# A change to a kernel

A Trainium2 kernel in raw Bass. Each change is traced through the code before it is run; then its result is given, and at the end why.

## The inputs

From the reference program:

~~~python
D_MODEL = 1024
BATCH = 1
SEQ = 256
DEPTH = 2
DEC_BATCH = 8
DEC_SEQ = 1
PAST_LEN = 2048
PAGE_SIZE = 128
GLA_HEADS = 4
GLA_DK = D_MODEL // 2 // GLA_HEADS
GLA_DV = D_MODEL // GLA_HEADS
GLA_RANK = 16
GLA_NORMALIZER = 16.0
GLA_CHUNK = 64
ATT_HEADS = 16
ATT_KV_HEADS = 4
ATT_DH = D_MODEL // ATT_HEADS
IDX_HEADS = 8
IDX_DH = 64
TOPK_MAX = 256
ATT_QBLK = 32
N_BUCKETS = 32
MAX_DISTANCE = 128
N_EXPERTS = 64
TOP_K = 8
N_GROUPS = 8
TOPK_GROUPS = 4
EXPERT_FF = 256
SHARED_FF = 256
ROUTE_SCALE = 2.5
MOE_BLK = 128
EPS = 1e-6
N_GLA_LAYERS = (DEPTH + 1) // 2
N_DSA_LAYERS = DEPTH // 2
kernel_name = 'gla_dsa_moe_hybrid_step'
~~~

The reference program's inputs, by name, type and shape:

~~~text
x_prompt: float32 [1, 256, 1024]
x_sample: float32 [8, 1, 1024]
c_prompt: float32 [1, 1024]
c_sample: float32 [8, 1024]
state_gla: float32 [1, 8, 4, 128, 256]
cache_k: float32 [1, 160, 128, 4, 64]
cache_v: float32 [1, 160, 128, 4, 64]
cache_idx_k: float32 [1, 160, 128, 64]
page_table: int32 [8, 16]
rel_bias: float32 [32, 16]
w_ada: float32 [2, 1024, 6144]
b_ada: float32 [2, 6144]
norm_mix: float32 [2, 1024]
norm_ffn: float32 [2, 1024]
norm_final: float32 [1024]
gla_w_in: float32 [1, 1024, 3088]
gla_w_g2: float32 [1, 16, 512]
gla_b_g2: float32 [1, 512]
gla_gnorm: float32 [1, 256]
gla_w_out: float32 [1, 1024, 1024]
dsa_w_in: float32 [1, 1024, 2120]
dsa_idx_ln_g: float32 [1, 64]
dsa_idx_ln_b: float32 [1, 64]
dsa_w_out: float32 [1, 1024, 1024]
moe_w_router: float32 [2, 1024, 64]
moe_router_bias: float32 [2, 64]
moe_w_gate: float32 [2, 64, 1024, 256]
moe_w_up: float32 [2, 64, 1024, 256]
moe_w_down: float32 [2, 64, 256, 1024]
shared_w_gate: float32 [2, 1024, 256]
shared_w_up: float32 [2, 1024, 256]
shared_w_down: float32 [2, 256, 1024]
~~~

## The kernel

This version passes the check below. Parts that the changes do not touch are left out, as marked.

~~~python
from contextlib import ExitStack
import math
import numpy as np
import concourse.bass as bass
from concourse import mybir
from concourse.bass import IndirectOffsetOnAxis, ds
F32 = mybir.dt.float32
BF16 = mybir.dt.bfloat16
I32 = mybir.dt.int32
U32 = mybir.dt.uint32
ALU = mybir.AluOpType
ACT = mybir.ActivationFunctionType
# ... lines 13 to 15 left out
KT = D // P
SEQ, DEC = 256, 8
TOK = SEQ + DEC
TP = 3 * P
TT = 3
GH, GDK, GDV, CH = 4, 128, 256, 64
NE, TOPK, NG, TOPG, FF = 64, 8, 8, 4, 256
# ... lines 23 to 38 left out
for _name, _w in (("ident", 128), ("tri", 128), ("gmask", 128), ("slot", 64), ("fold", 9), ("gtri", 64),
                  ("valid", 3), ("pcol", 1), ("jcol", 1), ("iota", NOV), ("scanm", 256),
                  ("m16", 128), ("rev", 128), ("expand", 128), ("cau", 128), ("row", 1), ("kvsel", 4), ("ones", 1), ("ones1024", 128),
# ... lines 42 to 55 left out
def constants():
    c = {k: np.zeros((P, w), np.float32) for k, (_, w) in CONST.items()}
    p, f = np.arange(P)[:, None], np.arange(P)[None, :]
    c["ident"][:] = p == f
# ... lines 60 to 79 left out
    c["ones1024"][:] = 1 / 1024
# ... lines 81 to 118 left out
def build(nc, ins, outs):
    ctx = ExitStack()
    with ctx:
# ... lines 122 to 124 left out
        def S(name):
            if name not in sems:
                sems[name] = ctx.enter_context(nc.semaphore(name))
            return sems[name]
# ... lines 129 to 143 left out
        PS = ctx.enter_context(nc.psum_tensor("PS", [P, 8, 512], F32))
        cst = sb("cst", [P, NCONST])
        K = {k: cst[:, o:o + w] for k, (o, w) in CONST.items()}
        ring = sb("ring", [P, WS, 3, THIRD])
        xT = sb("xT", [P, KT, TOK])
        hT = sb("hT", [P, KT, TP])
# ... lines 150 to 185 left out
        def bank(i, n=512):
# ... lines 187 to 219 left out
        def item_ready(eng, item):
            s, n = item
            eng.wait_ge(S(f"slot_loaded{s}"), 48 * n)
# ... lines 223 to 242 left out
        it_ada = [plan(3), None]
        it_gla = []
        for n_ada in (2, 2, 1, 0):
            it_gla += plan(1)
            it_ada[0] += plan(n_ada)
        it_gout = plan(2)
        it_sh = [plan(1)[0], None]
        after = [(it_sh[0][0] + i) % WS for i in range(1, WS)]
        it_ada[1] = plan(4, at=after)
# ... lines 252 to 258 left out
        it_ada[1] += plan(4, at=[sa, sd, sb_, sc_])
# ... lines 260 to 298 left out
        def pe_setup():
            pe.wait_ge(S("setup_in"), N_SETUP)
            pe.wait_ge(S("c_silu"), 1)
            for k in range(KT):
                m = pe.transpose(PS[:, 0, 16 * k:16 * k + 9], crow2[0:9, k * P:(k + 1) * P], K["ident"][0:9, 0:9])
            m = pe.transpose(PS[:, 1, 0:48], vrow[0:48, :], K["ident"][0:48, 0:48])
            pe.wait_ge(S("page_rep"), 1)
            pe.transpose(PS[:, 1, 160:168], ptx[0:DEC, :], K["ident"][0:DEC, 0:DEC])
            m = pe.transpose(PS[:, 1, 64:160], brow[0:96, :], K["ident"][0:96, 0:96])
            m.then_inc(S("front_pe"), 1)
            pe.wait_ge(S("x_in"), 48)
            for t in range(TT):
                n = P if t < 2 else DEC
                for half in range(2):
                    for k in range(4):
                        m = pe.transpose(PS[:, 2 + 2 * t + half, k * P:k * P + n],
                                         xrow[0:n, t, (4 * half + k) * P:(4 * half + k + 1) * P], K["ident"][0:n, 0:n])
# ... lines 316 to 320 left out
        def dve_setup():
            dv(dve.memset(cT[:], 0.0))
            dv(dve.memset(hT[:], 0.0))
# ... lines 324 to 349 left out
        def sp_ada(l, items=range(8)):
            for i in items:
                if l and i >= 4:
                    load_wide(it_ada[l][i], ins["w_ada"][l], 768 * i)
                else:
                    load_item(it_ada[l][i], [ada_src(l, 3 * i + t) for t in range(3)])
        def sp_ada_head():
            s, _ = it_ada[0][2]
            for t in range(2):
                sp.dma_start(ring[:, s, t, :], ada_src(0, 6 + t)[:, 0, :]).then_inc(S(f"slot_loaded{s}"), 16)
        def sp_ada_head_last():
            s, _ = it_ada[0][2]
            sp.wait_ge(S(f"slot_loaded{s}"), 32)
            sp.dma_start(ring[:, s, 2, :], ada_src(0, 8)[:, 0, :]).then_inc(S(f"slot_loaded{s}"), 16)
        def pe_ada_sum(l, i, banks, thirds=range(3), used=True):
            item = it_ada[l][i]
            s, _ = item
            for t in thirds:
                u, _, width, ks = ada_third(l, 3 * i + t)
                w = ring[:, s, t, :].rearrange("p (k n) -> p k n", n=width)
                q = width // 4
                for kk, k in enumerate(ks):
                    for g in range(4):
                        m = pe.matmul(PS[32 * g:32 * g + 32, banks[u], 0:q], cT[:, k, :], w[:, kk, q * g:q * g + q],
                                      start=(k == 0), stop=(k == KT - 1), skip_group_check=True)
                if ks[-1] == KT - 1 and t < 2:
                    m.then_inc(S("front_pe"), 1)
            if used:
                m.then_inc(S(f"slot_used{s}"), 1)
        def pe_ada_turn(u, b):
            pe.wait_ge(S("mod_rows"), u + 1)
            if u:
                pe.wait_ge(S("mod_T"), u)
            n, c0 = (2, 512) if u == 4 else (4, 0)
            for j in range(n):
                m = pe.transpose(PS[:, b, P * j:P * j + P], mrow[:, c0 + P * j:c0 + P * j + P], K["ident"])
            m.then_inc(S("mod_fold"), 1)
        ADA_SUMS = {0: 8, 1: 9, 3: 10}
        def act_ada_sum(u, b):
# ... lines 389 to 391 left out
            else:
                item = it_ada[l][(t0 + n) // 3 - 1]
# ... lines 394 to 400 left out
        def dve_ada_unit(u, b):
            l, _, _, c0, width = ADA_UNITS[u]
            n, f0 = width // 512, c0 // P
            dve.wait_ge(S("mod_fold"), u + 1)
            dve.tensor_tensor(modT2[:, l, f0:f0 + 4 * n, :].rearrange("p (g j) c -> p j g c", j=n),
                              PS[:, b, 0:P * n].rearrange("p (j g c) -> p j g c", j=n, g=4)[:, :, :, 0:9],
                              bc(bT[:, 48 * l + f0:48 * l + f0 + 4 * n].rearrange("p (g j) -> p j g", j=n), 3, 9), ALU.add).then_inc(S("mod_T"), 1)
        def late_rows(i):
            if i < 6:
                return kvt[:, 0:3]
            if i < 7:
                return hT[:, 4:7, 0:2 * P]
            return ring[:, it_ada[1][7][0], 0, 0:768].rearrange("p (a n) -> p a n", a=3)
        def pe_late_rows(i, b, b2=None):
            s, _ = it_ada[1][i]
            item_ready(pe, it_ada[1][i])
            for t in range(3):
                for kk in range(2):
                    for g in range(4):
                        m = pe.matmul(PS[32 * g:32 * g + 32, (b2 or b + 1) if t == 2 else b, 256 * (t % 2):256 * (t % 2) + 256],
                                      cT[:, 2 * g + kk, :], wide(s)[:, 2 * g + kk, 256 * t:256 * t + 256],
                                      start=(kk == 0), stop=(kk == 1), skip_group_check=True)
# ... lines 423 to 431 left out
        def pe_late_fold(i, b, c0):
            s, _ = it_ada[1][i]
            pe.wait_ge(S("mod_rows"), i + 2)
            for j in range(6):
                m = pe.matmul(PS[:, b, c0 + 16 * j:c0 + 16 * j + 9], late_rows(i)[:, j // 2, P * (j % 2):P * (j % 2) + P], K["fold"],
                              start=True, stop=True)
            m.then_inc(S("mod_fold"), 1)
            if i == 7:
                pe.wait_ge(S("mod_fold"), 9)
                pe.sem_inc(S(f"slot_used{s}"), 1)
        def dve_late(i, b, c0):
            dve.wait_ge(S("mod_fold"), i + 2)
            dve.tensor_tensor(modT2[:, 1, 6 * i:6 * i + 6, :], PS[:, b, c0:c0 + 96].rearrange("p (k c) -> p k c", c=16)[:, :, 0:9],
                              bc(bT[:, 48 + 6 * i:54 + 6 * i], 2, 9), ALU.add).then_inc(S("mod_T"), 1)
        norm_sq = arena[:, 0:KT * TOK].rearrange("p (k t) -> p k t", k=KT)
        XSQ = [0, 1, 9, 25, 33]
        COLS = [slice(0, P), slice(P, TOK)]
        def act_norm(n, sqbuf, b, between=None):
            if n % 2:
                for k in range(KT):
                    act.wait_ge(S("mix_added"), 8 * ((n - 1) // 2) + k + 1)
                    act.activation(sqbuf[:, k, :], xT[:, k, :], ACT.Square).then_inc(S("x_sq"), 1)
            elif n:
                for h in range(2):
                    for k in range(KT):
                        act.wait_ge(S("ffn_added"), 16 * (n // 2 - 1) + 8 * h + k + 1)
                        act.activation(sqbuf[:, k, COLS[h]], xT[:, k, COLS[h]], ACT.Square).then_inc(S("x_sq"), 1)
                for h in range(2):
                    act.wait_ge(S("x_ms"), n + (n // 2 - 1) + h + 1)
                    act.activation(rstd[:, COLS[h]], PS[:, b + h, COLS[h]], ACT.Sqrt, bias=K["eps"]).then_inc(S("x_rms"), 1)
                return
            else:
                act.wait_ge(S("x_new"), n + 1)
                act.activation(sqbuf[:], xT[:], ACT.Square).then_inc(S("x_sq"), 1)
            if between is not None:
                between()
            act.wait_ge(S("x_ms"), n + n // 2 + 1)
            act.activation(rstd[:], PS[:, b, 0:TOK], ACT.Sqrt, bias=K["eps"]).then_inc(S("x_rms"), 1)
        def pe_norm(n, sqbuf, b):
            if n:
                for h in range(2):
                    for k in range(KT):
                        pe.wait_ge(S("x_sq"), XSQ[n] + 8 * h + max(k, 3 * (1 - h)) + 1)
                        m = pe.matmul(PS[:, b + h, COLS[h]], K["ones1024"], sqbuf[:, k, COLS[h]], start=(k == 0), stop=(k == KT - 1))
                    m.then_inc(S("x_ms"), 1)
                return
            for k in range(KT):
                pe.wait_ge(S("x_sq"), XSQ[n] + (k + 1 if n else 1))
                m = pe.matmul(PS[:, b, 0:TOK], K["ones1024"], sqbuf[:, k, :], start=(k == 0), stop=(k == KT - 1))
            m.then_inc(S("x_ms"), 1)
        def pe_warm(n):
            for _ in range(n):
# ... lines 484 to 490 stand in the diff
            if n % 2 == 0 and n:
                for h in range(2):
                    dve.wait_ge(S("x_rms"), n + (n // 2 - 1) + h + 1)
                    ins_ = dve.reciprocal(rstd[:, COLS[h]], rstd[:, COLS[h]])
                dv(ins_)
                return
            dve.wait_ge(S("x_rms"), n + n // 2 + 1)
            dv(dve.reciprocal(rstd[:], rstd[:]))
        def dve_rms_all(n):
            dve_rms(n)
            dv(dve.tensor_tensor(hT[:, :, 0:TOK], xT[:], bc(rstd[:], 1, KT), ALU.mult))
        def dve_mod_scale(l, part):
            modT = modT2[:, l]
            scale = modT[:, 24 * part + 8:24 * part + 16, :]
            v0 = (VROW["ffn"] if part else VROW["mix"]) + 8 * l
            dv(dve.tensor_scalar(modA[:], scale, 1.0, None, ALU.add))
            dv(dve.tensor_tensor(modA[:], modA[:], bc(vT[:, v0:v0 + 8], 2, 9), ALU.mult))
        def dve_modulate(l, part):
            shift = modT2[:, l, 24 * part:24 * part + 8, :]
            dv(dve.tensor_tensor(hT[:, :, SEQ:TOK], hT[:, :, SEQ:TOK], modA[:, :, 1:9], ALU.mult))
            dve.tensor_tensor(hT[:, :, SEQ:TOK], hT[:, :, SEQ:TOK], shift[:, :, 1:9], ALU.add)
            for k in range(KT):
                dve.tensor_scalar(hT[:, k, 0:SEQ], hT[:, k, 0:SEQ], modA[:, k, 0:1], shift[:, k, 0:1],
                                  ALU.mult, ALU.add).then_inc(S("h_ready"), 1)
        def dve_norm(n, l, part, b):
            shift = modT2[:, l, 24 * part:24 * part + 8, :]
            tail = hT[:, :, SEQ:TOK]
            def scaled(k):
                return dve.scalar_tensor_tensor(out=hT[:, k, 0:SEQ], in0=xT[:, k, 0:SEQ], scalar=modA[:, k, 0:1],
# ... lines 520 to 529 left out
        def act_shift(n, l, part):
            shift = modT2[:, l, 24 * part:24 * part + 8, :]
            for k in range(KT):
                act.wait_ge(S("h_scaled"), KT * (n - 1) + k + 1)
                act.activation(hT[:, k, 0:SEQ], hT[:, k, 0:SEQ], ACT.Identity, bias=shift[:, k, 0:1]).then_inc(S("h_ready"), 1)
# ... lines 535 to 557 left out
        on = [ring[:, it_gout[0][0], 2, D * T:D * T + D] for T in range(2)] + [hT.rearrange("p k t -> p (k t)")[:, 2 * D:2 * D + GDV]]
# ... lines 559 to 581 left out
        def pe_gla():
            pe.wait_ge(S("small_in"), 32)
            for k in range(KT):
                pe_chunk(0, k)
                m = pe.matmul(PS[0:16, 0, 0:TOK], wg1[:, k, :], hT[:, k, 0:TOK], start=(k == 0), stop=(k == KT - 1))
# ... lines 587 to 591 left out
            pe.wait_ge(S("mod_T"), 1)
            for m_ in range(24):
                item = it_gla[m_ // 6]
                if m_ % 6 == 0:
                    item_ready(pe, item)
# ... lines 597 to 604 left out
                for k in range(KT):
                    m = pe.matmul(PS[:, b, 0:TOK], w8_[:, k, (m_ % 6) * P:(m_ % 6 + 1) * P], hT[:, k, 0:TOK],
# ... lines 607 to 611 left out
                if m_ == 1:
                    pe.wait_ge(S("softplus"), 1)
                    item_ready(pe, it_ada[0][2])
                    pe_ada_sum(0, 2, GLA_SUM, (2,))
                if m_ in (3, 5, 9, 11, 13):
                    i = {3: 3, 5: 4, 9: 5, 11: 6, 13: 7}[m_]
                    if i == 6:
                        pe_ada_turn(1, 6)
                    item_ready(pe, it_ada[0][i])
                    pe_ada_sum(0, i, GLA_SUM)
                if m_ == 15:
                    pe_ada_turn(2, 6)
                    pe.wait_ge(S("mod_T"), 3)
# ... lines 625 to 629 left out
        def pe_gla_core(step):
            if step == 0:
                for T in range(2):
                    for j in range(8):
                        m = pe.transpose(PS[:, 2 + 2 * T + j // 4, (j % 4) * P:(j % 4 + 1) * P], pT[:, 8 + j, T * P:(T + 1) * P], K["ident"])
                    m.then_inc(S("gla_pe"), 1)
                for h in range(GH):
                    q = slice(64 * (h % 2), 64 * (h % 2) + DEC)
                    pe.matmul(PS[q, 6, (h // 2) * P:(h // 2 + 1) * P], pT[:, 4 + h, SEQ:TOK], K["ident"], start=True, stop=True)
                    for v in range(2):
                        m = pe.matmul(PS[q, 7, (h // 2) * GDV + v * P:(h // 2) * GDV + (v + 1) * P], pT[:, 8 + 2 * h + v, SEQ:TOK], K["ident"], start=True, stop=True)
                m.then_inc(S("gla_pe"), 1)
            elif step == 1:
                pe.wait_ge(S("gla_dve"), GD["v_tok"] + 2)
                for T in range(2):
                    for h in range(GH):
                        m = pe.transpose(PS[:, 4 + T, h * P:(h + 1) * P], kd[:, h, T * P:(T + 1) * P], K["ident"])
# ... lines 647 to 679 left out
        def pe_within(T):
            b0 = 2 if T else 6
            for h in range(GH):
                m = pe.matmul(PS[:, b0 + h // 2, (h % 2) * GDV:(h % 2 + 1) * GDV], attS[:, T, h, :], vtok[:, T, h * GDV:(h + 1) * GDV],
                              start=(h % 2 == 0), stop=False, skip_group_check=True)
        def pe_across(c):
# ... lines 686 to 688 left out
            for h in range(GH):
                m = pe.matmul(PS[q, b0 + h // 2, (h % 2) * GDV:(h % 2 + 1) * GDV], qb[:, h, c * CH:(c + 1) * CH], Sst[(c - 1) % 2][:, h, :],
                              start=False, stop=True, skip_group_check=True)
            m.then_inc(S("across"), 1)
        def pe_gla_rest():
            pe_outer(3)
            pe.wait_ge(S("proj_act"), 8)
            for h in range(GH):
                pe.matmul(PS[32 * h:32 * h + 32, 0, 0:GDV], K["expand"][64:P, 0:32], cst[64:P, 0:GDV], start=True, stop=False, skip_group_check=True)
# ... lines 698 to 710 left out
            pe_warm(3)
            pe.wait_ge(S("on_ready"), 3)
            for v in range(2):
                m = pe.transpose(PS[:, 1, v * P:(v + 1) * P], on[2][:, v * P:(v + 1) * P], K["ident"])
# ... lines 715 to 723 left out
        def pe_sample_o(b):
            pe.wait_ge(S("sstate"), b + 1)
            for h in range(GH):
                m = pe.matmul(PS[32 * h:32 * h + DEC, 0, 0:GDV], qm[:, h, b, :], sbuf[b % NS][:, h, :], start=False, stop=(b == DEC - 1),
                              skip_group_check=True)
            m.then_inc(S("so"), 1)
        def pe_turn_on(T, half, b, ready):
# ... lines 731 to 733 left out
            for j in range(4):
                m = pe.transpose(PS[:, b, j * P:(j + 1) * P], on[T][:, (4 * half + j) * P:(4 * half + j + 1) * P], K["ident"])
            m.then_inc(S("on_turned"), 1)
        def pe_out_proj(items, src, n):
            for k in range(KT):
                item = items[k // 4]
                if k % 4 == 0:
                    item_ready(pe, item)
# ... lines 742 to 744 left out
                for kk in range(KT):
                    m = pe.matmul(PS[:, 4 + k % 4, 0:TOK], w3[:, kk, (k % 2) * P:(k % 2 + 1) * P], src[:, kk, :],
                                  start=(kk == 0), stop=(kk == KT - 1))
# ... lines 748 to 755 left out
        def dve_out_proj(n):
            if n == 0:
                dve.memset(hT[:, :, TOK:TP], 0.0)
            dve.wait_ge(S("mod_T"), 8 if n else 3)
# ... lines 760 to 765 left out
        def dve_gla():
# ... lines 767 to 769 left out
            for m_ in range(16):
# ... lines 771 to 787 left out
                if m_ == 12:
# ... lines 789 to 795 left out
                    dve_ada_unit(1, 6)
            dve_ada_unit(2, 6)
# ... lines 798 to 879 left out
        def act_gla():
# ... lines 881 to 883 left out
            for h in range(GH):
                ins_ = act.activation(Lg[:, h, :], PS[:, 4 + h, 0:TOK], ACT.Exp, bias=nb[:, h:h + 1], scale=-1.0)
            ac(ins_)
            act.activation(Lg, Lg, ACT.Ln, bias=K["ones"][:, 0:1], scale=1.0).then_inc(S("softplus"), 1)
            act.wait_ge(S("softplus"), 1)
            act.activation(eg, Lg[:, :, SEQ:TOK], ACT.Exp, scale=-1 / 16)
            act.wait_ge(S("gla_dve"), GD["dL"] + 1)
            act.activation(qe, dL, ACT.Exp, scale=-1 / 16).then_inc(S("exps"), 1)
            act.activation(ke, dL, ACT.Exp, scale=1 / 16).then_inc(S("exps"), 1)
            act.wait_ge(S("gla_dve"), GD["dE"] + 1)
            act.activation(dL, dL, ACT.Exp, scale=1 / 16).then_inc(S("exps"), 1)
            act.activation(cL, cL, ACT.Exp, scale=-1 / 16).then_inc(S("exps"), 1)
# ... lines 896 to 902 left out
            for T in range(TT):
# ... lines 904 to 906 left out
                if T < 2:
# ... lines 908 to 911 left out
                    act.activation(oms[:, 0:GH], oms[:, 0:GH], ACT.Sqrt, bias=K["eps"], scale=1 / GDV).then_inc(S("o_rms"), 1)
                else:
                    act.wait_ge(S("so"), DEC)
                    ac(act.activation(on[2], PS[:, 0, 0:GDV], ACT.Square, accum_out=oms[:, 0:1]))
                    act.activation(oms[:, 0:1], oms[:, 0:1], ACT.Sqrt, bias=K["eps"], scale=1 / GDV).then_inc(S("o_rms"), 1)
# ... lines 917 to 985 left out
        eT = arena[:, 0:TP]
        accS = xgT[0].rearrange("p k c -> p (k c)")[0:104, 0:256]
        wr = mrow[:, 0:KT * NE].rearrange("p (k e) -> p k e", k=KT)
        rb = mrow[:, 512:512 + NE]
        hrow_d = [nc.dram_tensor(f"h_rows{l}", (TOK, D), F32, kind="Internal").ap() for l in range(2)]
        PER = dict(route_w=32, logits=1, hrow_T=3, hrow_sb=3, route_exp=1, sh_gu=1, mask=1, place=1,
                   sh_h=1, nch=1, base=1, places=1, QR_T=1, OV=1,
                   over_T=1, sh_silu=1, hrow_out=48, acc=1, lists=7, sel=7, sel_used=7, sh_acc=1)
# ... lines 994 to 1009 left out
        def sp_router(l):
# ... lines 1011 to 1014 left out
            sp.dma_start(wr, ins["moe_w_router"][l].rearrange("(k p) e -> p k e", p=P)).then_inc(S("route_w"), 16)
# ... lines 1016 to 1024 left out
        def sp_experts(l):
# ... lines 1026 to 1030 left out
            sp.wait_ge(S("lists"), PER["lists"] * l + 7)
# ... lines 1032 to 1037 left out
                    load_expert(it_ex[l][u][0], e, l, M(l, f"over_loaded{u}"))
            sp.wait_ge(M(l, "y"), n2 * 2 + NE)
        def route_pe(eng, l, name):
            eng.wait_ge(S("route_pe"), PER["route_pe"] * l + RP[name] + 1)
        def route_dve(eng, l, name):
            eng.wait_ge(S("route_dve"), PER["route_dve"] * l + RD[name] + 1)
        NEXT_SUM = {3: 0, 4: 2}
        def pe_route(l):
# ... lines 1046 to 1056 stand in the diff
                for half in range(2):
                    for k in range(4):
                        m = pe.transpose(PS[0:n, 1 + 2 * T + half, k * P:(k + 1) * P], hT[:, 4 * half + k, T * P:T * P + n], K["ident"])
# ... lines 1060 to 1066 stand in the diff
            m.then_inc(S("route_pe"), 1)
            turn_h(1)
            turn_h(2)
            s = it_sh[l][0]
            wd2 = ring[:, s, 2, :].rearrange("p (k n) -> p k n", k=2)
            def shared_in(t, j, ks=range(KT)):
                for k in ks:
# ... lines 1074 to 1091 stand in the diff
                    m = pe.matmul(PS[:, 1, T * NE:(T + 1) * NE], (triB if T2 == T else onesB)[:], Mb[:, T2, :], start=(T2 == 0), stop=(T2 == T))
# ... lines 1093 to 1115 stand in the diff
            m = pe.matmul(PS[0:NE, 5, 480:481], K["tri"][0:NE, 0:NE], nch[0:NE, :], start=True, stop=True)
            m.then_inc(S("route_pe"), 1)
            route_dve(pe, l, "sh_h")
            for T in range(TT):
                m = pe.transpose(PS[0:NE, 6, T * P:(T + 1) * P], Qall[:, T, 0:NE], K["ident"])
                m = pe.transpose(PS[0:NE, 7, T * P:(T + 1) * P], Rall[:, T, 0:NE], K["ident"])
# ... lines 1122 to 1135 stand in the diff
            m.then_inc(S("sh_acc"), 1)
            pe.wait_ge(S("sh_acc"), PER["sh_acc"] * l + 1)
            pe.sem_inc(S(f"slot_used{s}"), 1)
            route_dve(pe, l, "OV")
        def pe_over(l):
            for T in range(TT):
                m = pe.matmul(PS[:, 6, T * NOV:(T + 1) * NOV], QT[0:NE, T, :], OV[0:NE, :], start=True, stop=False)
                m = pe.matmul(PS[:, 6, T * NOV:(T + 1) * NOV], K["ones1024"][0:NE, :], OVc[0:NE, :], start=False, stop=True)
                m = pe.matmul(PS[:, 6, 128 + T * NOV:128 + (T + 1) * NOV], RT[0:NE, T, :], OV[0:NE, :], start=True, stop=True)
            m = pe.matmul(PS[0:1, 6, 256:256 + NOV], K["pcol"][0:NE, :], OV[0:NE, :], start=True, stop=True)
            m = pe.matmul(PS[0:1, 6, 304:305], K["ones"][0:NE, :], nch[0:NE, :], start=True, stop=True)
            m.then_inc(S("route_pe"), 1)
        LIST_IN = {0: 1, 1: 2, 2: 3, 4: 4, 5: 5, 7: 6}
        LIST_COL = {1: 256, 3: 326, 4: 396}
# ... lines 1150 to 1153 left out
        def pe_between(l, n):
# ... lines 1155 to 1160 left out
            else:
                if n in (2, 4):
                    pe.wait_ge(S("lists"), PER["lists"] * l + LIST_IN[n])
                pe_lists(l, LIST_IN[n])
        def pe_bank6(l, n):
            if n == 4:
                pe.wait_ge(S("over_sb"), l + 1)
            elif n in (2, 6, 8):
                pe.wait_ge(S("lists"), PER["lists"] * l + LIST_IN[n - 1] + 1)
        def pe_lists(l, i):
            pe.wait_ge(S("sel"), PER["sel"] * l + i + 1)
            for m2 in range(7 * i, 7 * i + 7):
                for T in range(TT):
                    m = pe.matmul(list_at(i)[:, 10 * (m2 - 7 * i):10 * (m2 - 7 * i) + 10].rearrange("p (b c) -> p b c", c=5), Sel[:, T, m2 - 7 * i, :],
                                  MV[:, 2 * m2:2 * m2 + 2, T, :], start=(T == 0 and i not in LIST_COL), stop=(T == TT - 1), skip_group_check=True)
            m.then_inc(S("sel_used"), 1)
        def pe_turn_half(l, m, src, nth, half):
# ... lines 1178 to 1182 left out
            for k in range(4):
                ins_ = pe.transpose(PS[:, 6, k * P:(k + 1) * P], xv[:, 4 * half + k, :], K["ident"])
            ins_.then_inc(M(l, "tx"), 1)
        def pe_add(oh, rows, parts):
            for c in parts:
                T, j = c // 2, c % 2
                for y in rows:
                    if c < 4:
                        ins_ = pe.matmul(PS[:, c, :], oh[:, T * P:(T + 1) * P], y[:, 512 * j:512 * j + 512],
                                         start=False, stop=True, skip_group_check=True)
                        continue
                    for j in range(4):
                        ins_ = pe.matmul(PS[32 * j:32 * j + DEC, 4, 0:256], oh[:, SEQ:TOK], y[:, 256 * j:256 * j + 256],
                                         start=False, stop=True, skip_group_check=True)
            return ins_
        def pe_add_pair(l, m, par, parts):
# ... lines 1199 to 1203 left out
            if 4 in parts and isinstance(m, int) and m < 4:
                pe.wait_ge(S("lists"), PER["lists"] * l + (2, 4, 5, 6)[m])
# ... lines 1206 to 1208 left out
        def pe_body(l, i, n, h2, u, s, wsem, wval, over):
# ... lines 1210 to 1220 left out
            for k in range(KT):
                for half in range(2):
                    m = pe.matmul(PS[64 * half:64 * half + 64, 5, 0:256].rearrange("p (g n) -> p g n", g=2), rows[:, k, CAP * b:CAP * b + CAP],
                                  gu[:, :, k, half * P:(half + 1) * P], start=(k == 0), stop=(k == KT - 1), skip_group_check=True)
# ... lines 1225 to 1234 left out
            pe.transpose(PS[:, 5, 256:384], hm[b], K["ident"]).then_inc(M(l, "th"), 1)
# ... lines 1236 to 1241 left out
            pe.wait_ge(M(l, "hT"), n + 1)
            if not isinstance(n, int) or n >= 1:
                pe.wait_ge(M(l, "ysb"), n)
            for kk in range(2):
                for j in range(2):
                    m = pe.matmul(PS[64 * j:64 * j + 64, 7, :], hTt[b][:, kk * CAP:(kk + 1) * CAP],
                                  ring[:, s, 2, kk * D + 512 * j:kk * D + 512 * j + 512], start=(kk == 0), stop=(kk == 1), skip_group_check=True)
# ... lines 1249 to 1256 left out
        def main_and_overflow(eng, l, body, between=None):
# ... lines 1258 to 1265 left out
            eng.wait_ge(S("lists"), PER["lists"] * l + 7)
# ... lines 1267 to 1287 left out
        def pe_combine(l):
            pe.wait_ge(S("acc_row0"), 2 * l + 1)
            for k in range(KT):
                m = pe.transpose(PS[:, k // 4, P * (k % 4):P * (k % 4) + P], ysb[0][:, k * P:(k + 1) * P], K["ident"])
# ... lines 1292 to 1294 left out
            for k in range(KT):
                q = slice(32 * (k // 2), 32 * (k // 2) + DEC)
                m = pe.transpose(PS[:, 4 + k // 2, DEC * (k % 2):DEC * (k % 2) + DEC], accS[q, P * (k % 2):P * (k % 2) + P], K["ident"][q, q])
            m.then_inc(S("acc_T"), 1)
            pe.wait_ge(S("acc_row0"), 2 * l + 2)
            for k in range(KT):
                m = pe.transpose(PS[:, 2 + k // 4, P * (k % 4):P * (k % 4) + P], ysb[1][:, k * P:(k + 1) * P], K["ident"])
# ... lines 1302 to 1310 left out
        def dve_route(l):
            for b in range(2):
                dve.memset(xg[b], 0.0)
            dve.memset(gidx, 0)
            dve.tensor_tensor_scan(iot, K["ones"].broadcast_to([P, TOK]), K["ones"].broadcast_to([P, TOK]), -1.0, ALU.mult, ALU.add)
            dve.tensor_copy(MV[:, :, :, 0], bc(K["pcol"].broadcast_to([P, TT]), 1, NB))
            for T in range(TT):
                dve.memset(MV[:, :, T, 1:2], float(T + 1))
            f = lambda a: a.rearrange("p t e -> p (t e)")
# ... lines 1320 to 1326 stand in the diff
            dve.sem_inc(S("route_dve"), 1)
            for j in range(24):
                ins_ = dve.max(gm[:, j, :], f(sel)[:, 8 * j:8 * j + 8])
            dv(ins_)
            dv(dve.tensor_tensor(gs, gm[:, :, 0], gm[:, :, 1], ALU.add))
            g3 = gs.rearrange("p (t g) -> p t g", g=8)
            v4 = lambda a: a.rearrange("p t (g h) -> p t g h", g=8)
            dv(dve.tensor_tensor(v4(c1), bc(g3, 2, 8), bc(g3, 3, 8), ALU.is_gt))
# ... lines 1335 to 1367 left out
            if l == 0:
                dve_ada_unit(3, 3)
            route_pe(dve, l, "base")
            dv(dve.tensor_copy(base[0:NE, :], PS[0:NE, 5, 480:481]))
            dv(dve.tensor_scalar(OVc[0:NE, :], K["iota"][0:NE, :], base[0:NE, :], None, ALU.is_ge))
            dv(dve.tensor_scalar(OVb[0:NE, :], K["iota"][0:NE, :], base[0:NE, :], None, ALU.subtract))
            route_dve(dve, l, "nch")
            dv(dve.scalar_tensor_tensor(out=OV[0:NE, :], in0=OVb[0:NE, :], scalar=nch[0:NE, :], in1=OVc[0:NE, :], op0=ALU.is_lt, op1=ALU.mult))
            dv(dve.tensor_scalar(OVb[0:NE, :], OVb[0:NE, :], 1.0, -1024.0 * CAP, ALU.add, ALU.mult))
            dv(dve.tensor_tensor(OVc[0:NE, :], OVb[0:NE, :], OV[0:NE, :], ALU.mult))
            route_pe(dve, l, "QR_T")
# ... lines 1379 to 1385 stand in the diff
            dve.tensor_copy(Qall[:, :, NE:NB], PS[:, 6, 0:TT * NOV].rearrange("p (t e) -> p t e", e=NOV))
            dve.tensor_copy(Rall[:, :, NE:NB], PS[:, 6, 128:128 + TT * NOV].rearrange("p (t e) -> p t e", e=NOV))
            dve.tensor_copy(eid[0:1, :], PS[0:1, 6, 256:256 + NOV])
            dv(dve.tensor_scalar(nprf[0:1, :], PS[0:1, 6, 304:305], 0.5, 0.25, ALU.mult, ALU.add))
            dve.tensor_scalar(npr[0:1, :], nprf[0:1, :], 1.0, None, ALU.max).then_inc(S("over_sb"), 1)
            dve_split(NE, NB)
        def dve_sel(l, i):
            if i:
# ... lines 1394 to 1398 left out
        def dve_list(l, i):
# ... lines 1400 to 1410 left out
            dve.scalar_tensor_tensor(out=gidx[:, g], in0=t1[:, g], scalar=-128.0, in1=t3[:, g],
                                     op0=ALU.add, op1=ALU.add).then_inc(S("lists"), 1)
# ... lines 1413 to 1480 left out
            dve.wait_ge(S("ffn_added"), 2 * KT * (l + 1))
            dve.sem_inc(S("x_new"), 1)
        def act_combine(l):
            act.wait_ge(S("acc"), 3 * l + 2)
            act.copy(ysb[0].rearrange("p (b n) -> p b n", b=2), PS[:, 0:2, :]).then_inc(S("acc_row0"), 1)
            act.wait_ge(S("acc"), 3 * l + 3)
            act.copy(ysb[1].rearrange("p (b n) -> p b n", b=2), PS[:, 2:4, :]).then_inc(S("acc_row0"), 1)
# ... lines 1488 to 1494 stand in the diff
                act.copy(hrow[0:n, T, :], PS[0:n, 1 + 2 * T:3 + 2 * T, :].rearrange("p b n -> p (b n)")).then_inc(S("hrow_sb"), 1)
                act.wait_ge(S("hrow_sb"), PER["hrow_sb"] * l + (T + 1))
                act.dma_start(hrow_d[l][T * P:T * P + n, :], hrow[0:n, T, :]).then_inc(S("hrow_out"), 16)
            if l == 0:
                act_ada_sum(3, 0)
            route_pe(act, l, "sh_gu")
            act.activation(sgS, PS[:, 4:6, 0:TOK], ACT.Silu).then_inc(S("sh_silu"), 1)
            if l == 0:
                act_ada_sum(4, 2)
        def act_experts(l):
            def body(i, n, h2, u, over):
# ... lines 1506 to 1511 left out
                act.copy(hTt[b], PS[:, 5, 256:384]).then_inc(M(l, "hT"), 1)
# ... lines 1513 to 1529 left out
        def pool_experts(l):
            def all_lists():
                pool.wait_ge(S("lists"), PER["lists"] * l + 7)
            pool.wait_ge(S("lists"), PER["lists"] * l + 1)
# ... lines 1534 to 1610 left out
        A2.append(hT[:, 0:4, 0:2 * P])
# ... lines 1612 to 1642 left out
        def sp_dsa():
# ... lines 1644 to 1654 left out
            sp.wait_ge(S("mod_T"), 5)
# ... lines 1656 to 1692 left out
        def pe_tile(j):
# ... lines 1694 to 1696 left out
            if j in (0, 5, 11):
                item_ready(pe, item)
# ... lines 1699 to 1705 left out
            for k in range(KT):
                if j == 0:
                    pe_chunk(2, k)
                if kind in ("q", "ki"):
                    for r in range(2):
                        c0 = 512 if kind == "ki" else 256 * r + 64 * g
                        m = pe.matmul(PS[64 * r:64 * r + 64, tile_bank(j), 0:TOK], w[:, k, c0:c0 + 64],
                                      hT[:, k, 0:TOK], start=(k == 0), stop=(k == KT - 1), skip_group_check=True)
                    continue
                c0 = P * g if kind == "qi" else 512 + P * g
                m = pe.matmul(PS[:, tile_bank(j), 0:TOK], w[:, k, c0:c0 + P], hT[:, k, 0:TOK], start=(k == 0), stop=(k == KT - 1))
# ... lines 1717 to 1720 left out
        def pe_dsa():
            pe_warm(7)
# ... lines 1723 to 1730 left out
            for k in range(KT):
                m = pe.matmul(PS[0:IH, 4, 0:TOK], wide_a(s)[:, k, 576:584], hT[:, k, 0:TOK], start=(k == 0), stop=(k == KT - 1))
# ... lines 1733 to 1736 left out
            for r in range(2):
                q = slice(64 * r, 64 * r + 64)
                for o in range(2):
                    m = pe.matmul(PS[64 * o:64 * o + 64, 6 + r, 0:32], K["ident"][q, q], qiT[q, :, SEQ:TOK], start=True, stop=True)
# ... lines 1741 to 1743 left out
            for T in range(2):
                pe.transpose(PS[:, 4, 8 * T:8 * T + 8], wiT[0:IH, T * P:(T + 1) * P], K["ident"][0:IH, 0:IH])
# ... lines 1746 to 1757 left out
            def turn_keys(c):
                for u in range(4):
                    for t in range(4):
                        for o in range(2):
                            m = pe.matmul(PS[64 * o:64 * o + 64, 4 + u, t * P:(t + 1) * P], raw[u][:, o, 256 * c + 64 * t:256 * c + 64 * t + 64], K["ident"], start=(t == 0), stop=True, skip_group_check=True)
                m.then_inc(S("keys_T"), 1)
            def score_keys(c):
                pe.wait_ge(S("relu"), 5 + c)
                for u in range(4):
                    m = pe.matmul(PS[32 * u:32 * u + 32, c, :], Qidx[:, u, :], KTc[c % 2][:, u, :], start=True, stop=True, skip_group_check=True)
# ... lines 1768 to 1777 left out
            for u in range(4):
                m = pe.matmul(PS[32 * u:32 * u + 32, 4, 0:1], Qidx[:, u, :], kin2[:, u:u + 1], start=True, stop=True, skip_group_check=True)
# ... lines 1780 to 1783 left out
            for c in range(16):
                for o in range(2):
                    pe.matmul(PS[64 * o:64 * o + 64, 5, 0:P], Bm[:, 15 - c + 64 * o:79 - c + 64 * o], Rl[:, P * c:P * c + P],
                              start=(c == 0), stop=(c == 15), skip_group_check=True)
            for o in range(2):
                m = pe.matmul(PS[64 * o:64 * o + 64, 5, P:P + 1], Bm[:, 64 * o:64 * o + 64], rself, start=True, stop=True, skip_group_check=True)
            m.then_inc(S("dsa_pe"), 1)
            for j in range(5, 15):
# ... lines 1792 to 1794 left out
                elif j == 12:
                    pe_late_fold(4, 1, 256)
# ... lines 1797 to 1801 left out
            pe_late_fold(5, 3, 256)
            pe_tile(16)
            pe.wait_ge(S("dproj_act"), 16)
            pe.wait_ge(S("mod_T"), 7)
# ... lines 1806 to 1811 left out
            def logits(it):
# ... lines 1813 to 1816 left out
                for g in range(4):
                    dst = PS[:, g // 2, 256 * (g % 2):256 * (g % 2) + 2 * P] if T else PS[:, it % 2, P * g:P * g + P]
                    pe.matmul(dst, qT[r, (kv // 2) * 4 + g, T * P:(T + 1) * P], kT[r, kv // 2, 0:P * (T + 1)],
                              start=(g % (2 if T else 4) == 0), stop=False, skip_group_check=True)
                if it == 0:
                    pe.wait_ge(S("Mb"), 64)
                if T:
                    for b in range(2):
                        m = pe.matmul(bank(b), K["rev"], Mb_[:, 4 * kv + 2 * b:4 * kv + 2 * b + 2, :], start=False, stop=True, skip_group_check=True)
                else:
                    m = pe.matmul(bank(it % 2), K["rev"], Mb_[:, 4 * kv:4 * kv + 4, P:2 * P], start=False, stop=True, skip_group_check=True)
                m.then_inc(S("asc"), 1)
            def turn_probs(it):
# ... lines 1830 to 1833 left out
                for st in range(T + 1):
                    for g in range(4):
                        m = pe.transpose(PS[:, 4 + 2 * b2 + st, g * P:(g + 1) * P], A2[it % 3][:, g, st * P:(st + 1) * P], K["ident"])
# ... lines 1837 to 1852 left out
            for T in range(2):
                for i in range(2):
                    pe.transpose(PS[:, 4, 256 * T + P * i:256 * T + P * i + P], kT[:, i, T * P:(T + 1) * P], K["ident"])
                    pe.transpose(PS[:, 5, 256 * T + P * i:256 * T + P * i + P], vTt[:, i, T * P:(T + 1) * P], K["ident"])
                pe.transpose(PS[:, 6, 64 * T:64 * T + 64], kiT[0:64, T * P:(T + 1) * P], K["ident"][0:64, 0:64])
            for i in range(2):
                pe.transpose(PS[0:DEC, 7, P * i:P * i + P], kT[:, i, SEQ:TOK], K["ident"])
                pe.transpose(PS[0:DEC, 7, 256 + P * i:256 + P * i + P], vTt[:, i, SEQ:TOK], K["ident"])
            pe.transpose(PS[0:DEC, 6, 128:192], kiT[0:64, SEQ:TOK], K["ident"][0:64, 0:64]).then_inc(S("dsa_pe"), 1)
# ... lines 1862 to 1873 left out
            for h in range(2):
                for g in range(2):
                    m = pe.transpose(PS[:, 1, (2 * h + g) * P:(2 * h + g + 1) * P], OHt[:, h, 4 * g:4 * g + 4, :].rearrange("p b n -> p (b n)"), K["ident"])
            m.then_inc(S("dsa_pe"), 1)
            pe.wait_ge(S("kg_in"), 16 * 16)
            def turn_rows(b):
                if b >= 4:
                    pe.wait_ge(S("krow_sb"), b - 3)
                for Pq in range(2):
                    for h in range(2):
                        m = pe.transpose(PS[:, 4 + (b + 1) % 4, (2 * Pq + h) * P:(2 * Pq + h + 1) * P], Kg[:, h, b, P * Pq:P * Pq + P], K["ident"])
# ... lines 1885 to 1887 left out
            pe_late_fold(6, 4, 256)
            dve_at(pe, "Qs")
            pe.wait_ge(S("ohb_sb"), 1)
            for b in range(DEC):
                if b == 1:
                    pe.wait_ge(S("mod_T"), 8)
# ... lines 1894 to 1896 left out
                for Pq in range(2):
                    m = pe.matmul(PS[:, 0, 0:257], Qs[:, Pq, b * P:(b + 1) * P], KTs[b % 4][:, Pq, :], start=(b == 0 and Pq == 0), stop=False, skip_group_check=True)
                m.then_inc(S("klogit"), 1)
            for g in range(2):
                for h in range(2):
                    pe.matmul(PS[:, 0, P * h:P * h + P], RB[:, g, :], OHb[:, h, g, :], start=False, stop=False, skip_group_check=True)
                pe.matmul(PS[:, 0, 256:257], RB[:, g, :], DC["dist0"], start=False, stop=False, skip_group_check=True)
            pe.matmul(PS[:, 0, 255:257], K["m16"], selm, start=False, stop=True, skip_group_check=True).then_inc(S("dsa_pe"), 1)
# ... lines 1905 to 1907 left out
            pe_warm(3)
            dve_at(pe, "sprob")
            for h in range(2):
                m = pe.transpose(PS[:, 2, P * h:P * h + P], Sx[:, P * h:P * h + P], K["ident"])
            m.then_inc(S("dsa_pe"), 1)
            pe.matmul(PS[0:DEC, 3, 0:P], selfP, K["ident"], start=True, stop=True).then_inc(S("dsa_pe"), 1)
# ... lines 1914 to 1916 left out
            for b in range(DEC):
                pe.matmul(sums(b), Pn[0:DEC, AH * b:AH * (b + 1)], v8[0:DEC, :], start=(b < 4), stop=False, skip_group_check=True)
            pe.wait_ge(S("pt_sb"), 1)
            pe.wait_ge(S("vg_in"), 16 * 16)
            for h in range(2):
                for b in range(DEC):
                    m = pe.matmul(sums(b), PT[:, h, AH * b:AH * (b + 1)], Vg[:, h, b, :], start=False, stop=(h == 1), skip_group_check=True)
# ... lines 1924 to 1926 left out
            pe_warm(3)
            dve_at(pe, "osel")
            for b8 in range(2):
                m = pe.transpose(PS[:, 0, b8 * P:(b8 + 1) * P], Osel[:, b8 * P:(b8 + 1) * P], K["ident"])
# ... lines 1931 to 1933 left out
        def dve_dsa():
# ... lines 1935 to 2029 left out
            dve_late(4, 1, 256)
# ... lines 2031 to 2050 left out
            dve_late(5, 3, 256)
# ... lines 2052 to 2106 left out
            dve_late(6, 4, 256)
# ... lines 2108 to 2131 left out
        def act_dsa():
# ... lines 2133 to 2141 left out
            def key_relu(c):
                act.activation(Rl.rearrange("p (g r t) -> p t g r", r=8, t=16)[:, 4 * c:4 * c + 4], bank(c).rearrange("p (t g r) -> p t g r", t=4, r=8),
                               ACT.Relu, scale=IDH ** -0.5).then_inc(S("krelu"), 1)
            def relu(h):
# ... lines 2146 to 2148 left out
                act.activation(rl[h % 2], PS[:, h % 4, 0:384], ACT.Relu, scale=IDH ** -0.5).then_inc(S("relu"), 1)
# ... lines 2150 to 2166 left out
            act.activation(rself, PS[:, 4, 0:1], ACT.Relu, scale=IDH ** -0.5).then_inc(S("krelu"), 1)
            def exps(it):
                n = P * (it // 4 + 1)
                act.wait_ge(S("nmax"), it + 1)
                for g in range(4):
                    a = A2[it % 3][:, g, 0:n]
                    ins_ = act.activation(a, a, ACT.Exp, bias=nm[it % 2][:, g:g + 1], accum_out=rs[it % 2][:, g:g + 1])
# ... lines 2174 to 2223 left out
            act.activation(Sx[:, 0:257], PS[:, 0, 0:257], ACT.Exp, bias=mxn[:, 3:4], scale=DH ** -0.5, accum_out=mxn[:, 1:2]).then_inc(S("sexp"), 1)
# ... lines 2225 to 2243 left out
        def pe_final():
            pe_warm(6)
            for T in range(TT):
# ... lines 2247 to 2249 left out
                for k in range(KT):
                    m = pe.transpose(PS[0:n, 2 + 2 * T + k // 4, (k % 4) * P:(k % 4 + 1) * P], fin[:, k, T * P:T * P + n], K["ident"])
# ... lines 2252 to 2284 left out
        def _(pe_):
            pe_setup()
            pe_bias()
            item_ready(pe, it_ada[0][0])
            pe_ada_sum(0, 0, {0: 0})
            pe_norm(0, norm_sq, 3)
            item_ready(pe, it_ada[0][1])
            pe_ada_sum(0, 1, {0: 0})
            pe.wait_ge(S(f"slot_loaded{it_ada[0][2][0]}"), 32)
            pe_ada_sum(0, 2, {0: 0}, (0, 1), False)
            pe_ada_turn(0, 2)
# ... lines 2296 to 2299 left out
            pe_norm(2, norm_sq, 0)
# ... lines 2301 to 2304 left out
            pe_norm(4, norm_sq, 0)
            pe_final()
        @block.vector
        def _(dve_):
# ... lines 2309 to 2313 left out
            dve_ada_unit(0, 2)
            dve.wait_ge(S("mod_T"), 1)
# ... lines 2316 to 2325 left out
            dve_norm(3, 1, 1, 0)
            dve_route(1)
            dve_combine(1, dve_experts(1))
            dve_final()
        @block.scalar
        def _(act_):
            act_setup()
# ... lines 2333 to 2339 stand in the diff
            act_combine(0)
# ... lines 2341 to 2347 stand in the diff
            act_experts(1)
            act_combine(1)
            act_norm(4, norm_sq, 0)
            act_final()
        @block.gpsimd
        def _(pool_):
            pool_bias()
# ... lines 2355 to 2391 left out
~~~

## The check

Each version is built for the chip and then run in the instruction-level simulator with its race detector on. The run must end, and the outputs must be finite and agree with the reference within bounds. A version can fail by a data race, a semaphore race, a deadlock, NaN or inf, wrong values, a read of memory that it has not written, or a refusal by the build. The simulator fills memory that was never written with NaN and refuses most reads of bytes that still belong to an earlier tile.

## Change 1, to the kernel above

~~~diff
--- before.py
+++ after.py
@@ -484,7 +484,7 @@
                 pe.matmul(PS[:, 7, 0:256], K["ones1024"], cst[:, 0:256], start=True, stop=True)
         def pe_norm_tile(n, k):
             pe.wait_ge(S("x_sq"), XSQ[n] + k + 1)
-            m = pe.matmul(PS[:, 0, 0:TOK], K["ones1024"], norm_sq[:, k, :], start=(k == 0), stop=(k == KT - 1), skip_group_check=True)
+            m = pe.matmul(PS[:, 1, 0:TOK], K["ones1024"], norm_sq[:, k, :], start=(k == 0), stop=(k == KT - 1), skip_group_check=True)
             if k == KT - 1:
                 m.then_inc(S("x_ms"), 1)
         def dve_rms(n):
@@ -1046,11 +1046,12 @@
             if l:
                 pe_late_rows(7, 5)
             else:
-                pe_warm(7)
+                item_ready(pe, it_ada[1][0])
+                pe_ada_sum(1, 0, NEXT_SUM)
             pe.wait_ge(S("route_w"), PER["route_w"] * l + 32)
             for k in range(KT):
                 pe_chunk(2 * l + 1, k)
-                m = pe.matmul(PS[0:NE, 0, 0:TOK], wr[:, k, :], hT[:, k, 0:TOK], start=(k == 0), stop=(k == KT - 1))
+                m = pe.matmul(PS[0:NE, 7, 192:192 + TOK], wr[:, k, :], hT[:, k, 0:TOK], start=(k == 0), stop=(k == KT - 1))
             m.then_inc(S("route_pe"), 1)
             def turn_h(T):
                 n = P if T < 2 else DEC
@@ -1060,7 +1061,7 @@
                 m.then_inc(S("route_pe"), 1)
             turn_h(0)
             if l:
-                pe_late_fold(7, 7, 256)
+                pe_late_fold(7, 0, 256)
             pe.wait_ge(S("route_exp"), PER["route_exp"] * l + 1)
             for T in range(TT):
                 m = pe.transpose(PS[:, 7, T * NE:(T + 1) * NE], eT[0:NE, T * P:(T + 1) * P], K["ident"][0:NE, 0:NE])
@@ -1074,18 +1075,12 @@
                     m = pe.matmul(PS[:, 4 + 2 * t + j, 0:TOK], third(s, t)[:, k, j * P:(j + 1) * P], hT[:, k, 0:TOK], start=(k == 0), stop=(k == KT - 1))
                 return m
             if l == 0:
-                pe.wait_ge(S("hrow_sb"), 1)
-                item_ready(pe, it_ada[1][0])
-                pe_ada_sum(1, 0, NEXT_SUM)
+                item_ready(pe, it_ada[1][1])
+                pe_ada_sum(1, 1, NEXT_SUM)
             pe.wait_ge(S("hrow_sb"), PER["hrow_sb"] * l + 3)
             item_ready(pe, it_sh[l])
-            if l == 0:
-                shared_in(0, 0, range(4))
-                item_ready(pe, it_ada[1][1])
-                pe_ada_sum(1, 1, NEXT_SUM)
-            else:
-                shared_in(0, 0)
-                shared_in(0, 1)
+            shared_in(0, 0)
+            shared_in(0, 1)
             route_dve(pe, l, "mask")
             for T in range(TT):
                 for T2 in range(T + 1):
@@ -1093,23 +1088,17 @@
             for T in range(TT):
                 m = pe.matmul(PS[0:NE, 2, 0:1], Mb[:, T, :], onesB[:, 0:1], start=(T == 0), stop=(T == TT - 1))
             m.then_inc(S("route_pe"), 1)
+            shared_in(1, 0)
+            pe_lists(l, 0)
             if l == 0:
-                shared_in(0, 0, range(4, KT))
-                shared_in(0, 1, range(4))
-                pe_lists(0, 0)
-                shared_in(0, 1, range(4, KT))
-                pe.wait_ge(S("lists"), 1)
-                shared_in(1, 0)
                 route_dve(pe, 0, "nch")
                 item_ready(pe, it_ada[1][2])
                 pe_ada_sum(1, 2, NEXT_SUM)
-            else:
-                shared_in(1, 0)
-                pe_lists(l, 0)
             shared_in(1, 1).then_inc(S("route_pe"), 1)
             if l == 0:
                 item_ready(pe, it_ada[1][3])
                 pe_ada_sum(1, 3, NEXT_SUM)
+                pe.wait_ge(S("lists"), 1)
                 pe_ada_turn(3, 3)
             pe.wait_ge(S("sh_silu"), PER["sh_silu"] * l + 1)
             route_dve(pe, l, "nch")
@@ -1122,14 +1111,16 @@
             m.then_inc(S("route_pe"), 1)
             pe.wait_ge(S("lists"), PER["lists"] * l + 1)
             if l == 0:
-                pe_ada_turn(4, 0)
-                pe.wait_ge(S("mod_T"), 5)
-            pe.matmul(PS[:, 4, 256:466].rearrange("p (a n) -> p a n", a=2), K["ident"], hT[:, 0:2, TOK:TOK + 105], start=True, stop=True, skip_group_check=True)
+                pe_ada_turn(4, 4)
             for kk in range(2):
                 for T in range(2):
                     for j in range(2):
                         pe.matmul(PS[:, 2 * T + j, :], hsS[:, kk, T * P:(T + 1) * P], wd2[:, kk, 512 * j:512 * j + 512],
                                   start=(kk == 0), stop=(kk == 1), skip_group_check=True)
+            if l == 0:
+                pe.wait_ge(S("mod_T"), 5)
+            pe.matmul(PS[:, 4, 256:466].rearrange("p (a n) -> p a n", a=2), K["ident"], hT[:, 0:2, TOK:TOK + 105], start=True, stop=True, skip_group_check=True)
+            for kk in range(2):
                 for j in range(4):
                     m = pe.matmul(PS[32 * j:32 * j + DEC, 4, 0:256], hsS[:, kk, SEQ:TOK], wd2[:, kk, 256 * j:256 * j + 256],
                                   start=(kk == 0), stop=(kk == 1), skip_group_check=True)
@@ -1320,7 +1311,7 @@
             route_pe(dve, l, "e_T")
             dve.tensor_scalar(s_, PS[:, 7, 0:192].rearrange("p (t e) -> p t e", e=NE), 1.0, None, ALU.add).then_inc(S("route_dve"), 1)
             if l:
-                dve_late(7, 7, 256)
+                dve_late(7, 0, 256)
             route_dve(dve, l, "e")
             dv(dve.reciprocal(s_, s_))
             dv(dve.tensor_tensor(sel, s_, bc(rb, 1, TT), ALU.add))
@@ -1379,7 +1370,7 @@
             dve.tensor_copy(QT[0:NE], PS[0:NE, 6, 0:384].rearrange("p (t c) -> p t c", c=P))
             dve.tensor_copy(RT[0:NE], PS[0:NE, 7, 0:384].rearrange("p (t c) -> p t c", c=P)).then_inc(S("route_dve"), 1)
             if l == 0:
-                dve_ada_unit(4, 0)
+                dve_ada_unit(4, 4)
             dve_sel(l, 1)
         def dve_over(l):
             route_pe(dve, l, "over_T")
@@ -1488,7 +1479,7 @@
         def act_route(l):
             act.copy(eT[0:NE, TOK:TP], hT[0:NE, 0, TOK:TP])
             route_pe(act, l, "logits")
-            act.activation(eT[0:NE, 0:TOK], PS[0:NE, 0, 0:TOK], ACT.Exp, scale=-1.0).then_inc(S("route_exp"), 1)
+            act.activation(eT[0:NE, 0:TOK], PS[0:NE, 7, 192:192 + TOK], ACT.Exp, scale=-1.0).then_inc(S("route_exp"), 1)
             for T in range(TT):
                 n = P if T < 2 else DEC
                 route_pe(act, l, f"hrow_T{T}")
@@ -2333,7 +2324,7 @@
             act_norm(0, norm_sq, 3)
             act_ada_sum(0, 0)
             act_gla()
-            act_norm(1, norm_sq, 0)
+            act_norm(1, norm_sq, 1)
             act_shift(1, 0, 1)
             act_route(0)
             act_experts(0)
@@ -2341,7 +2332,7 @@
             act_norm(2, norm_sq, 0)
             act_shift(2, 1, 0)
             act_dsa()
-            act_norm(3, norm_sq, 0)
+            act_norm(3, norm_sq, 1)
             act_shift(3, 1, 1)
             act_late_rows(7, 5)
             act_route(1)
~~~

### Trace

1. Hunks in order.
 - `pe_norm_tile`: norm sums go from bank 0 to bank 1.
 - `pe_route` head, l=0: `pe_warm(7)` gives way to `item_ready` and `pe_ada_sum(1, 0, NEXT_SUM)`. Both layers: logits go from bank 0 to `PS[0:NE, 7, 192:192 + TOK]`.
 - `pe_late_fold(7, 7, 256)` becomes bank 0, columns 256 on.
 - Middle of `pe_route`: item 0's sum and the wait `hrow_sb >= 1` leave; item 1 moves ahead of the shared matmuls; the split `shared_in` pieces merge.
 - After the counts: both layers run `shared_in(1, 0)`, `pe_lists(l, 0)`; for l=0 the wait `lists >= 1` moves to just before `pe_ada_turn(3, 3)`.
 - `pe_ada_turn(4, 0)` becomes bank 4; `mod_T >= 5` and the zero matmul on bank 4 move after the bank 0-3 outputs; the `kk` loop is split.
 - `dve_late(7, 0, 256)`, `dve_ada_unit(4, 4)`, the Exp operand, and `act_norm(1, norm_sq, 1)` and `act_norm(3, norm_sq, 1)` follow.

2. Norm in bank 1: does every visible user follow? The writer is `PS[:, 1, 0:TOK]`; the reader is `act.activation(rstd[:], PS[:, b, 0:TOK], ...)` with b=1 for n=1 and n=3. The semaphore values of `x_ms` are unchanged. `dve_norm(3, 1, 1, 0)` keeps its last argument 0. `dve_norm` calls for n odd rest on `dve_rms(n)`, which takes no bank and works on `rstd`; the middle of `dve_norm` is left out, so whether it uses its `b` stays unread.

3. Who held bank 1 before? For n=1, `on[2]` was transposed into `PS[:, 1, ...]`. The first norm tile waits `x_sq >= 2`, which comes from a Square after `mix_added >= 1`, which needs the first output tile. That tile multiplies `src[:, kk, :]` for all eight kk, so all of `src` must be evacuated from PSUM. For n=3 the same chain runs after the decode transposes from bank 0. Bank 1 is free by data dependence.

4. Ada sums in bank 0 at the head of `pe_route(0)`. Two units fill 12 thirds: `pe_ada_turn` gives u=4 two blocks, and `n = width // 512`, so unit 4 has width 1024 and unit 3 width 2048. Unit 3 then takes one k per third, eight thirds: items 0, 1 and thirds 0, 1 of item 2. Unit 4 takes two k per third: item 2's last third and item 3. Item 0 therefore writes only bank 0, `q = 512`, k = 0, 1, 2. Does the ACT Sqrt still read bank 0 then? No: it reads bank 1 now. The earlier bank 0 readers are the decode outputs; `on_ready >= 3` is waited before the last turn in `pe_gla_rest`.

5. Does anything break the open accumulation in bank 0 between items 0 and 2? A `start` clears a whole bank by quadrant (the Trainium skill, PSUM page). Between them: logits on bank 7, `turn_h` on banks 1+2T and 2+2T (1 to 6), e_T on bank 7, shared on 4, 5 and 6, mask sums on 1, counts on 2. None is bank 0. `list_at(0)` is left out. In the before version it was also called while unit 3 was open after items 0 and 1, so its `start` cannot be in bank 0 without having broken that sum.

6. `front_pe`: the increment needs `ks[-1] == KT - 1 and t < 2`. Item 2, t=1 has k=7: one increment, as `ADA_SUMS[3] = 10` expects. Item 3 ends at t=2: none. Unchanged count.

7. Logits in bank 7. Columns 192 to 455 lie within 512. The latest earlier users are output tiles k=3 and 7 (`4 + k % 4`) and warm matmuls. Tile 7 is read by DVE before `mix_added`, then Square, norm and `h_ready`, on which the chunk wait stands. The Exp reads the same columns. The e_T transposes into `PS[:, 7, 0:192]` follow `route_exp >= 1`. Closed by that wait.

8. `pe_late_fold(7, 0, 256)` for l=1 sits before the `route_exp` wait. On bank 7 its 256..351 would have overlapped the logits 192..455 while ACT reads; bank 0 avoids that. The norm is in bank 1, so bank 0 is idle. `dve_late` reads the same place after `mod_fold >= 9`. The next bank 0 write is the shared output, behind `route_dve(pe, l, "nch")`, a later DVE tick than `dve_late`; DVE is strict FIFO (the Trainium skill, PSUM page).

9. The removed `hrow_sb >= 1` protected whatever followed it: item 1's sum needs only bank 0, and the next writes to banks 4, 5, 1 and 2 stand behind `hrow_sb >= 3`. Closed.

10. Item 2 writes bank 0 and, at t=2, bank 2 with `start`. Counts were in `PS[0:NE, 2, 0:1]`. `route_dve(pe, 0, "nch")` still precedes it. Is list 0 in bank 2, now without `lists >= 1` before item 2? `list_at` is not printed. The surviving wait stands before bank 3 is turned, which suits bank 3; the old wait right before `shared_in(1, 0)` suits bank 6, where the new order puts that matmul ahead, exactly as the l=1 branch had it. Bank 2 would race; nothing printed shows it there.

11. Deadlock? ACT order: Exp, three hrow copies, `act_ada_sum(3, 0)`, wait `sh_gu`, silu, `act_ada_sum(4, 2)`. PE reaches item 2 needing hrow copies, mask, sel and nch, none of which waits on `sh_gu`; it then gives `front_pe`, then `sh_gu`. `lists >= 1` now comes later on PE, after `sh_gu`, so it blocks less. The old PE also had it before `pe_ada_turn(3, 3)`, so DVE's list 0 lies before its `dve_ada_unit(3, 3)`. The order of `route_pe` increments (logits, hrow_T0, e_T, and so on) is kept.

12. Is item 0 loaded without help from later `pe_route` steps? SP's router loads are partly left out. The planned earlier slot owners (GLA, gout) are released by PE work before `pe_route`, so no printed cycle appears.

13. `pe_ada_turn(4, 4)`: writes `PS[:, 4, 0:256]`. Old contents, shared gate, are read by silu (`sh_silu` waited) and `route_dve sh_h` is waited. It also waits `mod_rows >= 5` and `mod_T >= 4`, so ACT has read banks 0 and 2 and DVE bank 3 before the outputs start on banks 0-3. `lists >= 1` is also waited. DVE reads `P * n = 256` columns of bank 4; PE touches bank 4 only after `mod_T >= 5`. DVE reaches `dve_ada_unit(4, 4)` right after the QT and RT copies: no cycle.

14. Zero matmul, then the decode rows: still in that order. Each `start` at kk=0 clears bits of its quadrant, not data; list matmuls at 256 on first overwrite or add to zero, as before. The last `m` is kk=1, j=3, and MATMULs complete in program order (TensorE page), so `sh_acc` covers banks 0-3.

15. Weighing: every moved bank has its reader moved and a wait behind it. The riskiest access is item 0's early sum into bank 0, closed by `act_norm(1, norm_sq, 1)`, which moves the concurrent Sqrt to bank 1. Residual doubt sits in the unread `dve_norm` body and `list_at(0)`; a race there would be the first fault. The forecast is a pass.

Verdict before the run: it passes the check (chance of passing: 77 in 100).

### Result

The version passed the check. It also gave the right result on a Trainium2 chip.

## Why change 1 passed

A near version failed with a data race:

~~~text
PsumBankConflict: PSUM bank conflict (core 0): PE WRITE(PS) and the earlier DVE READ(PS) both use PSUM bank 5, partitions 0-31, and nothing orders them: the earlier instruction is DVE instruction #270 and engine PE is only synchronized with DVE instructions through #269.
Prior Instruction I-5097 : DVE TensorCopy wait:S[route_pe]>=8 out=[dt.float32@arena_set+15158:[[17088, 64], [1, 1]]] in=[dt.float32@PS_set+3040:[[4096, 64], [1, 1]]]  update:S[dve_chain]++1
[cut]
~~~

From that version to this one:

~~~diff
--- before.py
+++ after.py
@@ -1112,6 +1112,5 @@
             pe.wait_ge(S("lists"), PER["lists"] * l + 1)
             if l == 0:
-                pe_ada_turn(4, 5)
-            pe.matmul(PS[:, 4, 256:466].rearrange("p (a n) -> p a n", a=2), K["ident"], hT[:, 0:2, TOK:TOK + 105], start=True, stop=True, skip_group_check=True)
+                pe_ada_turn(4, 4)
             for kk in range(2):
                 for T in range(2):
@@ -1119,4 +1118,8 @@
                         pe.matmul(PS[:, 2 * T + j, :], hsS[:, kk, T * P:(T + 1) * P], wd2[:, kk, 512 * j:512 * j + 512],
                                   start=(kk == 0), stop=(kk == 1), skip_group_check=True)
+            if l == 0:
+                pe.wait_ge(S("mod_T"), 5)
+            pe.matmul(PS[:, 4, 256:466].rearrange("p (a n) -> p a n", a=2), K["ident"], hT[:, 0:2, TOK:TOK + 105], start=True, stop=True, skip_group_check=True)
+            for kk in range(2):
                 for j in range(4):
                     m = pe.matmul(PS[32 * j:32 * j + DEC, 4, 0:256], hsS[:, kk, SEQ:TOK], wd2[:, kk, 256 * j:256 * j + 256],
@@ -1125,5 +1128,4 @@
             pe.wait_ge(S("sh_acc"), PER["sh_acc"] * l + 1)
             pe.sem_inc(S(f"slot_used{s}"), 1)
-            pe.wait_ge(S("mod_T"), 8 if l else 5)
             route_dve(pe, l, "OV")
         def pe_over(l):
@@ -1369,5 +1371,5 @@
             dve.tensor_copy(RT[0:NE], PS[0:NE, 7, 0:384].rearrange("p (t c) -> p t c", c=P)).then_inc(S("route_dve"), 1)
             if l == 0:
-                dve_ada_unit(4, 5)
+                dve_ada_unit(4, 4)
             dve_sel(l, 1)
         def dve_over(l):
~~~

The delicate place is unit 4's turn while the DVE works through the counts. In `pe_route(0)`, `pe_ada_turn(4, 4)` waits `mod_rows >= 5` and `mod_T >= 4`. The fourth `mod_T` comes from `dve_ada_unit(3, 3)`, and the DVE's next instruction is `dve.tensor_copy(base[0:NE, :], PS[0:NE, 5, 480:481])`. Nothing there orders the PE behind that copy.

The near version turned into bank 5. Its message names a TensorCopy over 64 partitions at PS element 3040, which is 5·512 + 480, so the base read. It is DVE #270, and the PE was synchronized only through #269, likely `dve_ada_unit(3, 3)`. The PE writer is cut from the message; it is likely the first transpose of `pe_ada_turn(4, 5)`.

Bank 4 avoids the pair. Its earlier reader, the silu, is covered by `sh_silu`. The turn is read by `dve_ada_unit(4, 4)`, and the moved `pe.wait_ge(S("mod_T"), 5)` holds the zero matmul and decode rows until then.

The rule is in the message, and the Trainium skill's PSUM page agrees: two engines on one bank and quadrant need an order, even at different columns.

The trace in hindsight. The forecast was right. Step 13 decided it: the `sh_silu` wait before the turn and `mod_T >= 5` after it close bank 4. It never looked at the base read in bank 5, the danger that the bank choice avoids. Step 15 named the early bank 0 sum as the riskiest access; that is a real risk and is closed as stated. 

Steps 2, 5, 10 and 12 leaned on left-out lines: the `dve_norm` body, `list_at(0)`, and SP's loads. Steps 3 and 7 took the evacuation of `src` and the DVE read before `mix_added` from unprinted code. The pass settles these doubts for the simulator, and the chip gave the right result.

To carry over. When a PE result is moved to another PSUM bank, list every pending reader of that bank and quadrant, even of one column, and check that the semaphore value the PE waits on is incremented by that read or a later compute instruction or drain on the reader's engine, or follows from a wait on such an increment.
